# A change to a kernel

A Trainium2 kernel in Tile for eight cores. Each change is traced through the code before it is run; then its result is given, and at the end why.

## The inputs

From the reference program:

~~~python
D_MODEL = 1024
BATCH = 1
SEQ = 512
DEPTH = 2
N_A_LAYERS = DEPTH // 2
N_B_LAYERS = DEPTH - N_A_LAYERS
D_SSM = D_MODEL
SSM_GROUP = 16
N_GROUPS = D_SSM // SSM_GROUP
STATE = 64
N_HEADS = 16
HEAD_DIM = 64
D_ATT = N_HEADS * HEAD_DIM
D_FF = 2816
CONV_W = 3
Q_BLOCK = 128
EPS = 1e-6
DT_MIN = 1e-3
DT_MAX = 1e-1
kernel_name = "yoco_s5_stickbreaking_convffn"
_drawn_inputs = setup_float32
def setup_float32(seed: int = 0) -> dict:
    key = jax.random.key(0)
    ks = jax.random.split(key, 24)
    f32 = jnp.float32
    nrm = lambda k, shape, s: jax.random.normal(k, shape, f32) * s
    n_idx = jnp.arange(STATE, dtype=f32)
    return {
        "x": jax.random.normal(ks[0], (BATCH, SEQ, D_MODEL), f32),
        "norm_mix": 1.0 + nrm(ks[1], (DEPTH, D_MODEL), 0.02),
        "norm_ffn": 1.0 + nrm(ks[2], (DEPTH, D_MODEL), 0.02),
        "norm_kv": 1.0 + nrm(ks[3], (D_MODEL,), 0.02),
        "norm_final": 1.0 + nrm(ks[4], (D_MODEL,), 0.02),
        "ssm_w_in": nrm(ks[5], (N_A_LAYERS, D_MODEL, D_SSM), D_MODEL ** -0.5),
        "ssm_a_re": -0.5 * jnp.exp(nrm(ks[6], (N_A_LAYERS, N_GROUPS, STATE), 0.05)),
        "ssm_a_im": math.pi * n_idx + nrm(ks[7], (N_A_LAYERS, N_GROUPS, STATE), 0.01),
        "ssm_log_dt": jax.random.uniform(ks[8], (N_A_LAYERS, N_GROUPS), f32,
                                         minval=math.log(DT_MIN), maxval=math.log(DT_MAX)),
        "ssm_b_re": nrm(ks[9], (N_A_LAYERS, N_GROUPS, STATE, SSM_GROUP), (2 * SSM_GROUP) ** -0.5),
        "ssm_b_im": nrm(ks[10], (N_A_LAYERS, N_GROUPS, STATE, SSM_GROUP), (2 * SSM_GROUP) ** -0.5),
        "ssm_c_re": nrm(ks[11], (N_A_LAYERS, N_GROUPS, SSM_GROUP, STATE), (2 * STATE) ** -0.5),
        "ssm_c_im": nrm(ks[12], (N_A_LAYERS, N_GROUPS, SSM_GROUP, STATE), (2 * STATE) ** -0.5),
        "ssm_d": nrm(ks[13], (N_A_LAYERS, N_GROUPS, SSM_GROUP), 1.0),
        "ssm_w_glu": nrm(ks[14], (N_A_LAYERS, D_SSM, 2 * D_MODEL), D_SSM ** -0.5),
        "kv_w": nrm(ks[15], (D_MODEL, 2 * D_ATT), D_MODEL ** -0.5),
        "attn_w_q": nrm(ks[16], (N_B_LAYERS, D_MODEL, D_ATT), D_MODEL ** -0.5),
        "attn_w_o": nrm(ks[17], (N_B_LAYERS, D_ATT, D_MODEL), D_ATT ** -0.5),
        "ffn_w_up": nrm(ks[18], (DEPTH, D_MODEL, 2 * D_FF), D_MODEL ** -0.5),
        "ffn_conv_w": nrm(ks[19], (DEPTH, CONV_W, 1, D_FF), CONV_W ** -0.5),
        "ffn_conv_b": nrm(ks[20], (DEPTH, D_FF), 0.01),
        "ffn_w_down": nrm(ks[21], (DEPTH, D_FF, D_MODEL), D_FF ** -0.5),
    }
def setup_float32(seed=0):
    import zlib
    import numpy as np
    out = dict(_drawn_inputs(seed))
    spreads = {}
    factors = {'norm_mix': 5.397,
     'norm_ffn': 2.792,
     'norm_kv': 5.365,
     'norm_final': 2.871,
     'ssm_a_re': 8.0,
     'ssm_b_re': 3.203,
     'ssm_b_im': 3.168,
     'ssm_c_re': 3.215,
     'ssm_c_im': 3.161,
     'ffn_conv_b': 8.0}
    for name, (base, spread) in spreads.items():
        noise = np.random.default_rng([zlib.crc32(name.encode()), seed]).standard_normal(out[name].shape)
        drawn = base * np.exp(spread * noise) if base else spread * noise
        out[name] = __import__('jax').numpy.asarray(drawn.astype(out[name].dtype))
    for name, factor in factors.items():
        out[name] = (out[name] * factor).astype(out[name].dtype)
    return out
def setup_inputs():
    return {k: jnp.asarray(v).astype(jnp.bfloat16) for k, v in setup_float32(0).items()}
~~~

## The kernel

This version passes the check below. Parts that the changes do not touch are left out, as marked.

~~~python
import math
from contextlib import ExitStack
import numpy as np
import concourse.bass as bass
from concourse import mybir
G8 = [list(range(8))]
ACT = mybir.ActivationFunctionType
ALU = mybir.AluOpType
BF = mybir.dt.bfloat16
F32 = mybir.dt.float32
HF = mybir.dt.float16
AX8 = ("core_a", "core_b", "hbm")
TWO_PI = 6.2831845
MAGIC = 12582912.0
def input_shard_spec():
    return {
        "ssm_w_in": (None, None, AX8),
        "ssm_a_re": (None, AX8, None),
        "ssm_a_im": (None, AX8, None),
        "ssm_log_dt": (None, AX8),
        "ssm_b_re": (None, AX8, None, None),
        "ssm_b_im": (None, AX8, None, None),
# ... lines 23 to 30 left out
def _consts():
# ... lines 32 to 46 left out
    kv = np.tile(np.arange(9)[None, :], (128, 1))
    cv = np.tile((8 * np.arange(64))[None, :], (128, 1))
# ... lines 49 to 54 left out
def kernel(tc, ins, outs):
# ... lines 56 to 60 left out
    NF = f32_np.shape[1]
    pid = nc.sync.partition_id()
    with tc.sbuf_pool(name="sb", bufs=1) as sb:
        def T(shape, dt, name, tag=None, bufs=1):
            if tag is None:
                return sb.tile(shape, dt, name=name)
            return sb.tile(shape, dt, name=name, tag=tag, bufs=bufs)
        ET = mybir.EngineType
        cur = [None, None]
        stack = ExitStack()
        def scratch(name, engines=()):
            stack.close()
            if name:
                cur[0] = stack.enter_context(tc.sbuf_pool(name=name, bufs=1, reuse_waits="tile"))
                cur[1] = stack.enter_context(tc.psum_pool(name="p" + name, bufs=1, reuse_waits="tile"))
                stack.enter_context(tc.manual_schedule(engines=set(engines)))
        scratch("sc1", (ET.Pool, ET.SP, ET.PE, ET.DVE, ET.Activation))
        def S(shape, dt, name, tag=None, bufs=1):
            if tag is None:
                return cur[0].tile(shape, dt, name=name)
            return cur[0].tile(shape, dt, name=name, tag=tag, bufs=bufs)
        def PS(tag, shape=(128, 512), dt=F32, bufs=None):
            return cur[1].tile(list(shape), dt, name=tag, tag=tag, bufs=bufs or {"mm": 6, "acc": 2, "tr": 2, "b4": 1}[tag])
        V, A, P, TE, SY = nc.vector, nc.scalar, nc.gpsimd, nc.tensor, nc.sync
# ... lines 85 to 110 left out
        CA = [S([128, 9, 4, 48], HF, f"CA{i}") for i in range(2)]
        mm_ = [S([128, 8, 64], HF, f"m{i}") for i in range(2)]
        rho = S([128, 8, 64], F32, "rho")
        V.memset(rho[:, :, 0:1], 0.0)
        for i in range(2):
            V.memset(CA[i][:, :, :, 16:32], 0.0)
            V.memset(mm_[i][:, :, 0:1], 0.0)
        A.dma_start(out=rowsA[0:8, :], in_=ins["ssm_a_re"][0].unsqueeze(1).to_broadcast([8, 2, 64]))
        A.dma_start(out=rowsA[8:16, :], in_=ins["ssm_a_im"][0].unsqueeze(1).to_broadcast([8, 2, 64]))
        A.dma_start(out=rowsN[:], in_=ins["norm_mix"].rearrange("l (k c) -> (l k) c", c=128))
        A.activation(warm[:], warm[:], ACT.Exp)
        P.dma_start(out=cb[:, 0:384], in_=b16_d[:, 0:384])
        P.dma_start(out=ldt[:], in_=ins["ssm_log_dt"][:, :].to_broadcast([128, 8]))
        for h in range(2):
            SY.dma_start(out=x0[32 * h:32 * h + 32, :], in_=ins["x"][0, bass.ds(pid * 32 + 256 * h, 32), :])
        P.dma_start(out=cf[:, 0:143], in_=f32_d[:, 0:143])
        bre = ins["ssm_b_re"][0].rearrange("g p h -> p g h")
        bim = ins["ssm_b_im"][0].rearrange("g p h -> p g h")
        P.dma_start(out=cnat[:, 0:64], in_=ins["ssm_c_re"][0].rearrange("g h p -> (g h) p"))
        P.dma_start(out=cnat[:, 64:128], in_=ins["ssm_c_im"][0].rearrange("g h p -> (g h) p"))
# ... lines 131 to 136 left out
        def after(d, gate):
            tc.add_manual_dep(d.ins, gate, mybir.DependencyInfo(mybir.DependencyClass.Sync, mybir.DependencyReason.DATA), reason="keeps the queue free for an exchange")
        def load_rest(gate):
# ... lines 140 to 146 left out
            SY.dma_start(out=xtok[:], in_=ins["x"][0].rearrange("(b p) c -> p b c", p=128)[:, :, bass.ds(pid * 128, 128)])
            def load_row(dst, src, eng=SY):
                for j in range(4):
                    eng.dma_start(out=dst[32 * j:32 * j + 32, :], in_=src[256 * j:256 * j + 256].unsqueeze(0).to_broadcast([32, 256]))
            def load_up(l, v, gate=None):
                src = ins["ffn_w_up"][l].rearrange("(k p) c -> p k c", p=128)
                for k, n in ((0, 2), (2, 1), (3, 2), (5, 1), (6, 2)):
                    d = SY.dma_start(out=wup[l][:, k:k + n, v, :], in_=src[:, k:k + n, bass.ds(pid * 352 + 2816 * v, 352)])
                    if gate is not None:
                        after(d, gate)
                        gate = None
            def load_down(l, gate=None):
                for i in range(3):
                    n = 128 if i < 2 else 96
                    for c in range(0, 1024, 512):
                        d = SY.dma_start(out=wdn[l][0:n, i, c:c + 512], in_=ins["ffn_w_down"][l, 128 * i:128 * i + n, c:c + 512])
                        if gate is not None:
                            after(d, gate)
                            gate = None
# ... lines 166 to 171 left out
            def load_q(gate):
                kvs = ins["kv_w"].rearrange("(k p) c -> p k c", p=128)
                qsrc = ins["attn_w_q"][0].rearrange("(k p) c -> p k c", p=128)
                for k in range(0, 8, 2):
                    d = SY.dma_start(out=wq[:, k:k + 2, :], in_=qsrc[:, k:k + 2, :])
                    if k == 0:
                        after(d, gate)
                    SY.dma_start(out=wkv[:, k:k + 2, 0, :], in_=kvs[:, k:k + 2, bass.ds(pid * 128, 128)])
                    SY.dma_start(out=wkv[:, k:k + 2, 1, :], in_=kvs[:, k:k + 2, bass.ds(pid * 128 + 1024, 128)])
                SY.dma_start(out=cb[:, 384:1024], in_=b16_d[:, 384:1024])
                load_o(0, 5)
            def load_o(k0, k1, gate=None):
                for k in range(k0, k1):
                    for c in range(0, 1024, 512):
                        d = SY.dma_start(out=wo[:, k, c:c + 512], in_=ins["attn_w_o"][0, 128 * k:128 * k + 128, c:c + 512])
                        if gate is not None:
                            after(d, gate)
                            gate = None
# ... lines 190 to 193 left out
        def allgather(src, name, n, tag=None, dt=HF, stream=None):
            dst = S([128, 8, n], dt, name, tag, 3)
            with tc.collective(replica_groups=G8, shared_outs=[dst[:]], sems=1, stream=stream) as cc:
                inc = cc.remote_dma_broadcast_einops(dst[:], src, remote_sem=cc.sems[0], repeat="R p f -> S p R f")
                cc.wait_inc(cc.sems[0], inc, acquire=[dst[:]])
            return dst
        def alltoall(src, shape, pattern, name, sizes=None, tag=None, stream=None):
            dst = S(shape, HF, name, tag, 1)
            with tc.collective(replica_groups=G8, shared_outs=[dst[:]], sems=1, stream=stream) as cc:
                inc = cc.remote_dma_broadcast_einops(dst[:], src, remote_sem=cc.sems[0], rearrange=pattern, sizes=sizes)
                cc.wait_inc(cc.sems[0], inc, acquire=[dst[:]])
            return dst
        R, RN = T([128, 16], F32, "R"), T([128, 16], F32, "RN")
# ... lines 207 to 214 left out
        def late_rows():
            pt = PS("tr")
            TE.matmul(pt[:, 0:8], rowsB[:, :], ident[0:8, 0:8], start=True, stop=True)
            V.tensor_copy(R2[:], pt[:, 0:8])
            pt = PS("tr")
            for i in range(3):
                n = 128 if i < 2 else 96
                TE.matmul(pt[0:n, 8 * i:8 * i + 8], crow[:, 128 * i:128 * i + n], ident[0:8, 0:8], start=True, stop=True, skip_group_check=True)
            V.tensor_copy(cwt[:, 0:2, :], pt[:, 0:16].rearrange("p (a b) -> p a b", a=2))
            V.tensor_copy(cwt[0:96, 2, :], pt[0:96, 16:24])
        def heat(n, tag="tr"):
            wt = PS(tag)
            for _ in range(n):
                TE.matmul(wt[:, 0:384], ident, cb[:, 0:384], start=True, stop=True)
        sq, f_, am, p1, p2 = (S([128, 2, 8], F32, n) for n in ("sq", "f", "am", "p1", "p2"))
        den = S([128, 8], F32, "den")
        araim = R[:, 0:16].rearrange("p (v g) -> p v g", v=2)
        shk, shc = [128, 9, 8], [128, 8, 64]
        angk, rdk, mag = (S(shk, F32, n) for n in ("angk", "rdk", "mag"))
        angc, rdc = S(shc, F32, "angc"), S(shc, F32, "rdc")
        kb = kvec.unsqueeze(2).to_broadcast(shk)
        V.memset(mag[:, 0], 1.0)
        prn = PS("acc")
        TE.matmul(prn[:, 0:16], rowsN[:, :], ident[0:16, 0:16], start=True, stop=True)
        dt_ = S([128, 8], F32, "dt_")
        A.activation(dt_[:], ldt[:], ACT.Exp)
        ar, th = S([128, 8], F32, "ar"), S([128, 8], F32, "th")
        V.tensor_tensor(ar[:], are, dt_[:], ALU.mult)
        A.activation(mag[:, 1], ar[:], ACT.Exp)
        V.tensor_copy(RN[:], prn[:, 0:16])
        V.scalar_tensor_tensor(th[:], aim, 1.0 / (2 * math.pi), dt_[:], op0=ALU.mult, op1=ALU.mult)
        V.tensor_tensor(angk[:], th[:].unsqueeze(1).to_broadcast(shk), kb, ALU.mult)
        V.tensor_tensor(mag[:, 2], mag[:, 1], mag[:, 1], ALU.mult)
        V.tensor_scalar(rdk[:], angk[:], MAGIC, MAGIC, op0=ALU.add, op1=ALU.subtract)
        V.tensor_tensor(mag[:, 3:5], mag[:, 1:3], mag[:, 2:3].to_broadcast([128, 2, 8]), ALU.mult)
        V.tensor_tensor(angk[:], angk[:], rdk[:], ALU.subtract)
        def cos_sin(ang, shape, name, dt=F32):
            cs = S([shape[0], 2] + shape[1:], dt, "cs" + name)
            ab = S(shape, F32, "ab" + name)
            A.activation(cs[:, 1], ang[:], ACT.Sin, scale=TWO_PI)
            A.activation(ab[:], ang[:], ACT.Abs)
            A.activation(cs[:, 0], ab[:], ACT.Sin, scale=-TWO_PI, bias=hpi)
            return cs
        csk = cos_sin(angk, shk, "k")
        pt = PS("tr")
        for b in range(8):
            TE.matmul(pt[:, 64 * b:64 * b + 64], x0[:, 128 * b:128 * b + 128], ident[0:64, 0:64], start=True, stop=True, skip_group_check=True)
        heat(5, "acc")
        h0T = [T([128, 8, 32], HF, f"h0T{h}") for h in range(2)]
        h0g = [S([128, 8, 256], HF, f"h0g{h}") for h in range(2)]
        rb0, rc0 = S([128, 8, 64], HF, "rb0"), S([128, 64], HF, "rc0")
        for h in range(2):
            V.tensor_tensor(h0T[h][:], pt[:, 0:512].rearrange("p (b h t) -> p h b t", b=8, h=2)[:, h],
                            g_nm0.unsqueeze(2).to_broadcast([128, 8, 32]), ALU.mult)
        V.tensor_copy(cnat[:, 128:192], cnat[:, 0:64])
        ptc = PS("tr")
        for v in range(2):
            TE.matmul(ptc[:, 128 * v:128 * v + 128], cnat[:, 64 * v:64 * v + 128], ident, start=True, stop=True, skip_group_check=True)
        heat(5)
        ss0, jk0 = S([64, 4], F32, "ss0"), S([64, 1024], HF, "jk0")
        XYc = S([128, 2, 8, 16], HF, "XYc")
        ARI, ARh, ARx = S([128, 2, 9, 8], F32, "ARI"), S([128, 2, 9, 8], HF, "ARh"), S([128, 2, 8, 8, 16], HF, "ARx")
        m1, m2 = (S([128, 2, 8, 16], F32, f"bm{i}") for i in range(2))
        with tc.collective(replica_groups=G8, shared_outs=[h0g[0][:], h0g[1][:], rb0[:]], sems=3) as cc:
            incs = [cc.remote_dma_broadcast_einops(h0g[h][:], h0T[h][:].rearrange("p k t -> p (k t)"), remote_sem=cc.sems[h],
                                                   repeat="R p f -> S p R f") for h in range(2)]
            P.tensor_tensor(angc[:], th[:].unsqueeze(2).to_broadcast(shc), cvec.unsqueeze(1).to_broadcast(shc), ALU.mult)
            V.tensor_tensor(mag[:, 5:9], mag[:, 1:5], mag[:, 4:5].to_broadcast([128, 4, 8]), ALU.mult)
            V.tensor_tensor(sq[:], araim, araim, ALU.mult)
            V.tensor_tensor(den[:], sq[:, 0], sq[:, 1], ALU.add)
            V.reciprocal(den[:], den[:])
            A.activation(jk0[:], x0[:], ACT.Square, accum_out=ss0[:, 0:1])
            V.tensor_tensor(ARI[:], csk[:], mag[:].unsqueeze(1).to_broadcast([128, 2, 9, 8]), ALU.mult)
            A.copy(ARx[:, 0], ARI[:, 0, 0:8, :].unsqueeze(3).to_broadcast([128, 8, 8, 16]))
            V.tensor_scalar(am[:, 0], ARI[:, 0, 1, :], 1.0, None, op0=ALU.subtract)
            V.tensor_copy(am[:, 1], ARI[:, 1, 1, :])
            V.tensor_tensor(p1[:], am[:], are.unsqueeze(1).to_broadcast([128, 2, 8]), ALU.mult)
            V.tensor_tensor(p2[:], am[:], aim.unsqueeze(1).to_broadcast([128, 2, 8]), ALU.mult)
            V.tensor_scalar(ss0[:, 2:3], ss0[:, 0:1], 1.0 / 1024, 1e-6, op0=ALU.mult, op1=ALU.add)
            P.tensor_tensor(ss0[:, 3:4], ss0[:, 2:3], mhalf[0:64], ALU.pow)
            V.tensor_tensor(f_[:, 0], p1[:, 0], p2[:, 1], ALU.add)
            V.tensor_tensor(f_[:, 1], p1[:, 1], p2[:, 0], ALU.subtract)
            V.tensor_tensor(f_[:], f_[:], den[:].unsqueeze(1).to_broadcast([128, 2, 8]), ALU.mult)
            V.tensor_scalar(rdc[:], angc[:], MAGIC, MAGIC, op0=ALU.add, op1=ALU.subtract)
            P.tensor_tensor(angc[:], angc[:], rdc[:], ALU.subtract)
            V.tensor_scalar(bst[:, 1], bst[:, 1], nsgn, None, op0=ALU.mult)
            V.tensor_copy(ARh[:], ARI[:])
            A.activation(XYc[:, 0].rearrange("p g h -> p (g h)"), ptc[:, 0:128], ACT.Copy, scale=sgn)
            A.mul(XYc[:, 1].rearrange("p g h -> p (g h)"), ptc[:, 128:256], -1.0)
            A.copy(ARx[:, 1], ARI[:, 1, 0:8, :].unsqueeze(3).to_broadcast([128, 8, 8, 16]))
            prb = PS("acc")
            TE.matmul(prb[:, 0:64], ss0[:, 3:4].to_broadcast([64, 128]), cf[0:64, 79:143], start=True, stop=True)
            for mt, v in ((m1, 0), (m2, 1)):
                V.tensor_tensor(mt[:], bst[:], f_[:, v, :].unsqueeze(1).unsqueeze(3).to_broadcast([128, 2, 8, 16]), ALU.mult)
            gate = V.tensor_copy(rc0[:], prb[:, 0:64])
            incs.append(cc.remote_dma_broadcast_einops(rb0[:], rc0[:], remote_sem=cc.sems[2], repeat="R p f -> S p R f"))
            for t, sm_, n_ in zip((h0g[0], h0g[1], rb0), cc.sems, incs):
                cc.wait_inc(sm_, n_, acquire=[t[:]])
        load_row, load_up, load_down, load_q, load_o = load_rest(gate.ins.name)
        XY = S([128, 2, 8, 16], HF, "XY")
        V.tensor_tensor(XY[:, 0], m1[:, 0], m2[:, 1], ALU.add)
        V.tensor_tensor(XY[:, 1], m1[:, 1], m2[:, 0], ALU.subtract)
        def ks(a, k):
            return a.unsqueeze(1).to_broadcast([128, k, 8, 16])
        def kg(v, k):
            return ARh[:, v, 0:k, :].unsqueeze(3).to_broadcast([128, k, 8, 16])
        c1, c2 = S([128, 9, 8, 16], HF, "c1"), S([128, 9, 8, 16], HF, "c2")
        P.tensor_tensor(c1[:], ks(XYc[:, 0], 9), kg(0, 9), ALU.mult)
        P.tensor_tensor(c2[:, 0:7], ks(XYc[:, 1], 7), kg(1, 7), ALU.mult)
        csc = cos_sin(angc, shc, "c", HF)
        cosT, sinT = csc[:, 0], csc[:, 1]
        q1, q2 = (S([128, 8, 8, 16], HF, n) for n in ("q1", "q2"))
        us, use = S([128, 8, 64], HF, "us"), S([128, 8, 2, 64], HF, "use")
        upp = [None, None]
        def umm(h):
            upp[h] = PS("acc")
            h0v = h0g[h][:].rearrange("p r (k t) -> p k r t", k=8)
            for k in range(8):
                TE.matmul(upp[h][:, 0:256].rearrange("p (r t) -> p r t", r=8), win[:, k, :], h0v[:, k], start=(k == 0), stop=(k == 7), skip_group_check=True)
        def us_norm(h):
            V.tensor_tensor(us[:, :, 32 * h:32 * h + 32].rearrange("p r (R c) -> p r R c", R=8),
                            upp[h][:, 0:256].rearrange("p (R c r) -> p r R c", R=8, r=8),
                            rb0[:, :, 32 * h:32 * h + 32].rearrange("p R (c r) -> p r R c", r=8), ALU.mult)
        V.tensor_tensor(q1[:], ks(XY[:, 0], 8), ARx[:, 0], ALU.mult)
        V.tensor_tensor(q2[:], ks(XY[:, 1], 8), ARx[:, 1], ALU.mult)
        umm(0)
        us_norm(0)
        umm(1)
        us_norm(1)
        def xtr():
            px = PS("tr")
            for b in range(4):
                TE.matmul(px[:, 128 * b:128 * b + 128], xtok[:, b, :], ident, start=True, stop=True, skip_group_check=True)
            A.copy(xT[:], px[:])
        W = S([128, 8, 192], HF, "W")
        ptw = [PS("tr", (128, 4, 128)) for _ in range(2)]
        for q in (q1, q2):
            for k in range(8):
                TE.matmul(ptw[k // 4][:, k % 4, :], q[:, k].rearrange("p g h -> p (g h)"), ident,
                          start=(q is q1 and k % 4 == 0), stop=(q is q2), skip_group_check=True)
        V.tensor_scalar(use[:, :, 0, :], us[:], mev, None, op0=ALU.mult)
        V.tensor_scalar(use[:, :, 1, :], us[:], mod_, None, op0=ALU.mult)
        A.copy(W[:, 0:4, 0:128], ptw[0][:])
        A.copy(W[:, 4:8, 0:128], ptw[1][:])
        V.tensor_scalar(W[:, 0:4, 128:192], ptw[0][:, :, 0:64], -1.0, None, op0=ALU.mult)
        V.tensor_scalar(W[:, 4:8, 128:192], ptw[1][:, :, 0:64], -1.0, None, op0=ALU.mult)
        V.tensor_tensor(c2[:, 7:9], ks(XYc[:, 1], 2), ARh[:, 1, 7:9, :].unsqueeze(3).to_broadcast([128, 2, 8, 16]), ALU.mult)
        pB = PS("b4", (128, 4, 512))
        def heatb(n):
            for _ in range(n):
                TE.matmul(pB[:, 3, 256:512], ident, cb[:, 0:256], start=True, stop=True, skip_group_check=True)
        heatb(4)
        for v in range(2):
            for r in (4, 5, 6, 7, 0, 1, 2, 3):
                for gp in range(4):
                    o = pB[:, gp, 0:256].rearrange("p (v e c) -> p v e c", v=2, e=2)[:, v]
                    TE.matmul(o, W[32 * gp:32 * gp + 32, 7 - r, 64 * v:64 * v + 128], use[32 * gp:32 * gp + 32, r],
                              start=(r == 4), stop=(r == 3), skip_group_check=True)
        for eng, e, k0, k1 in ((P, 1, 4, 9), (V, 0, 0, 9), (V, 1, 0, 4)):
            eng.tensor_tensor(CA[0][:, k0:k1, :, 32 * e:32 * e + 16],
                              c1[:, k0:k1].rearrange("p k (a e) h -> p k a e h", e=2)[:, :, :, e, :],
                              c2[:, k0:k1].rearrange("p k (a e) h -> p k a e h", e=2)[:, :, :, e, :], ALU.add)
        Bt, Bu, St = (S([128, 8, 64], HF, n) for n in ("Bt", "Bu", "St"))
        pv = pB[:, :, 0:256].rearrange("p g (v e c) -> p v g e c", e=2, v=2)
        A.copy(Bu[:].rearrange("p (g e) c -> p g e c", e=2), pv[:, 1])
        Kd, Kj = S([128, 128], HF, "Kd"), S([128, 8, 2, 16], HF, "Kj")
        dcf = S([128, 1], F32, "dcf")
        A.copy(dcf[:], dcol[:])
        A.mul(Kd[:], ident, dcf[:])
        P.tensor_copy(rho[:, :, 1:64], mag[:, 8, :].unsqueeze(2).to_broadcast([128, 8, 63]))
        yp = PS("acc")
        def heaty(n):
            for _ in range(n):
                TE.matmul(yp[:, 0:256], ident, cb[:, 0:256], start=True, stop=True, skip_group_check=True)
        heaty(4)
        pk = PS("acc")
        pkv = pk[:, 0:256].rearrange("p (j e h) -> p j e h", j=8, e=2)
        for gp in range(4):
            TE.matmul(pkv[32 * gp:32 * gp + 32], XY[:, 0, 2 * gp:2 * gp + 2, :].rearrange("p g h -> p (g h)"),
                      CA[0][:, 0:8, gp, :].rearrange("p k (e h) -> p k e h", e=3)[:, :, 0:3:2, :], start=True, stop=True, skip_group_check=True)
        for e, mk in enumerate((mev, mod_)):
            A.mul(Kj[:, :, e, :], pkv[:, :, e, :], mk)
        P.dma_start(out=cf[:, 143:399], in_=f32_d[:, 143:399])
        ypv = yp[:].rearrange("p (r c) -> p r c", r=8)
        def kpart(j):
            for gp in range(4):
                g = slice(32 * gp, 32 * gp + 32)
                TE.matmul(ypv[g, j:8, :], Kj[g, j].rearrange("p e h -> p (e h)"), us[g, 0:8 - j, :], start=False, stop=False, skip_group_check=True)
        for kk in range(0, 9, 3):
            px = PS("tr", (128, 3, 4, 2, 16))
            for e in range(2):
                TE.matmul(px[:, :, :, e, :], perm, CA[0][:, kk:kk + 3, :, 32 * e:32 * e + 16], start=(e == 0), stop=True, skip_group_check=True)
            if kk == 0:
                heaty(1)
            o = CA[1][:, kk:kk + 3, :, :]
            for e in range(2):
                A.copy(o[:, :, :, 32 * e:32 * e + 16], px[:, :, :, e, :])
            if kk == 3:
                heaty(2)
                TE.matmul(ypv[:], Kd[:], us[:], start=True, stop=False, skip_group_check=True)
                kpart(0)
        for j in range(1, 8):
            kpart(j)
        gl = T([128, 1], F32, "gl")
        A.activation(gl[:], warm[:], ACT.Gelu_apprx_tanh)
        V.tensor_tensor(Bt[:].rearrange("p (g e) c -> p g e c", e=2), pv[:, 0], cosT.rearrange("p (g e) c -> p g e c", e=2), ALU.mult)
        V.tensor_tensor(Bu[:], Bu[:], sinT, ALU.mult)
        V.tensor_tensor(Bt[:], Bt[:], Bu[:], ALU.add)
        V.tensor_tensor_scan(St[:].rearrange("p g c -> p (g c)"), rho[:].rearrange("p g c -> p (g c)"),
                             Bt[:].rearrange("p g c -> p (g c)"), 0.0, ALU.mult, ALU.add)
        for i, tb in enumerate((cosT, sinT)):
            V.tensor_tensor(mm_[i][:, :, 1:64], tb[:, :, 0:63], St[:, :, 0:63], ALU.mult)
        for i in range(2):
            for r in range(8):
                for e in range(2):
                    for gp in range(4):
                        TE.matmul(ypv[32 * gp:32 * gp + 32, r, :], CA[i][:, r + 1, gp, 16 * e:16 * e + 32],
                                  mm_[i][:, 2 * gp + e, :], start=False, stop=(i == 1 and e == 1), skip_group_check=True)
        ysb = [T([128, 256], HF, f"ysb{h}") for h in range(2)]
        yg = [T([128, 8, 256], HF, f"yg{h}") for h in range(2)]
        with tc.collective(replica_groups=G8, shared_outs=[y[:] for y in yg], sems=2, stream=1) as cc:
            incs = []
            for h in range(2):
                gate = A.activation(ysb[h][:].rearrange("p (c r) -> p c r", r=8), yp[:].rearrange("p (r h c) -> p h c r", r=8, h=2)[:, h], ACT.Gelu_apprx_tanh)
                incs.append(cc.remote_dma_broadcast_einops(yg[h][:], ysb[h][:], remote_sem=cc.sems[h], repeat="R p f -> S p R f"))
            for h in range(2):
                cc.wait_inc(cc.sems[h], incs[h], acquire=[yg[h][:]])
        xtr()
        heat(12)
        scratch("sc2", (ET.Pool, ET.SP, ET.PE, ET.DVE, ET.Activation))
        xs, xps = [None, None], [None, None]
        wqs, wks, wvs = (T([128, 8, 128], HF, n) for n in ("wqs", "wks", "wvs"))
        def fold():
            P.tensor_scalar(g_nm1, g_nm1, 0.125, None, op0=ALU.mult)
            P.tensor_tensor(wqs[:], wq[:], g_nm1.unsqueeze(2).to_broadcast([128, 8, 128]), ALU.mult)
            P.tensor_tensor(wks[:], wkv[:, :, 0, :], g_kv.unsqueeze(2).to_broadcast([128, 8, 128]), ALU.mult)
        def foldv(k0, k1, eng=None):
            if eng is not None:
                eng.tensor_tensor(wvs[:, k0:k1], wkv[:, k0:k1, 1, :], g_kv[:, k0:k1].unsqueeze(2).to_broadcast([128, k1 - k0, 128]), ALU.mult)
                return
            for k in range(k0, k1):
                A.mul(wvs[:, k, :], wkv[:, k, 1, :], g_kv[:, k:k + 1])
        def rowpack(lhs, w, base, pz, c0):
            for k in range(8):
                for j in range(4):
                    TE.matmul(pz[32 * j:32 * j + 32, c0:c0 + 256], lhs(k), w[:, k, base + 256 * j:base + 256 * j + 256],
                              start=False, stop=(k == 7), skip_group_check=True)
        gz, sqs, hbs, hv, rss, nts, rbs, gates = {}, {}, {}, {}, {}, {}, {}, {}
        hkf, xas, sls, xgs = {}, {}, {}, {}
        def glu(h):
            for v in (1, 0):
                gz[h, v] = PS("mm")
                for k in range(8):
                    TE.matmul(gz[h, v][:, 0:256], wg[:, k, v, :], yg[h][:, k, :], start=(k == 0), stop=(k == 7), skip_group_check=True)
        def glu2(h):
            sg = T([128, 256], F32, f"sg{h}")
            A.activation(sg[:], gz[h, 1][:, 0:256], ACT.Tanh, scale=0.5)
            V.scalar_tensor_tensor(sg[:], sg[:], 1.0, gz[h, 0][:, 0:256], op0=ALU.add, op1=ALU.mult)
            xa = T([128, 256], HF, f"xa{h}")
            V.scalar_tensor_tensor(xa[:], sg[:], gcf[:], xTg[:, 256 * h:256 * h + 256], op0=ALU.mult, op1=ALU.add)
            x1 = T([128, 256], HF, f"x1{h}")
            V.scalar_tensor_tensor(x1[:], sg[:], 0.5, xT[:, 256 * h:256 * h + 256], op0=ALU.mult, op1=ALU.add)
            xas[h] = x1, xa
        def asend(h, mid=None):
            x1, xa = xas[h]
            ga, sl = S([128, 8, 256], HF, f"ga{h}", "gx", 3), S([128, 8, 2], F32, f"sl{h}")
            xgs[h] = xg = T([128, 8, 32], HF, f"xg{h}")
            ssl = S([128, 2], F32, f"ssl{h}")
            with tc.collective(replica_groups=G8, shared_outs=[ga[:], sl[:], xg[:]], sems=3, stream=h) as cc:
                i0 = cc.remote_dma_broadcast_einops(ga[:], xa[:], remote_sem=cc.sems[0], repeat="R p f -> S p R f")
                sqx = S([128, 256], BF, f"sqx{h}", "sqx", 1)
                A.activation(sqx[:], x1[:], ACT.Square)
                if mid is not None:
                    mid()
                pt = PS("tr")
                for b in range(2):
                    TE.matmul(pt[:, b:b + 1], sqx[:, 128 * b:128 * b + 128], onef[:], start=True, stop=True, skip_group_check=True)
                V.tensor_copy(ssl[:], pt[:, 0:2])
                i1 = cc.remote_dma_broadcast_einops(sl[:], ssl[:], remote_sem=cc.sems[1], repeat="R p f -> S p R f")
                i2 = cc.remote_dma_broadcast_einops(xg[:], x1[:].rearrange("p (s t) -> p s t", s=8), remote_sem=cc.sems[2], rearrange="R p S f -> S p R f")
                cc.wait_inc(cc.sems[0], i0, acquire=[ga[:]])
                cc.wait_inc(cc.sems[1], i1, acquire=[sl[:]])
                cc.wait_inc(cc.sems[2], i2, acquire=[xg[:]])
            sls[h] = sl
            hkf[h] = lambda k: ga[:, k, :].rearrange("p (r t) -> p r t", r=8)
        ars = {}
        def ars1(h):
            ar = S([128, 4], F32, f"ar{h}")
            rh = S([128, 2], HF, f"arh{h}")
            V.tensor_reduce(ar[:, 0:2], sls[h][:].rearrange("p r b -> p b r"), mybir.AxisListType.X, ALU.add)
            V.tensor_scalar(ar[:, 0:2], ar[:, 0:2], 1.0 / 1024, 1e-6, op0=ALU.mult, op1=ALU.add)
            P.tensor_tensor(rh[:], ar[:, 0:2], mhalf.to_broadcast([128, 2]), ALU.pow)
            ars[h] = rh
        def ars2(h):
            pr = PS("tr")
            for b in range(2):
                TE.matmul(pr[:, 128 * b:128 * b + 128], ars[h][:, b:b + 1].to_broadcast([128, 128]), ident, start=True, stop=True, skip_group_check=True)
            rb = S([128, 256], HF, f"rba{h}")
            gates["rb", h] = A.copy(rb[:], pr[:, 0:256])
            rbs[h] = rb[:]
        def res(h, sm, l, m):
            if l:
                TE.matmul(sm[:, 0:256], m, xs[h][:], start=True, stop=False, skip_group_check=True)
                return
            for r in range(8):
                TE.matmul(sm[32 * (r // 2):32 * (r // 2) + 32, 128 * (r % 2):128 * (r % 2) + 128], xgs[h][:, r, :], ident,
                          start=(r % 2 == 0), stop=False, skip_group_check=True)
        def nsq(h, name):
            junk = S([128, 256], HF, "junk" + name, "junk", 2)
            ss = T([128, 1], F32, "ss" + name)
            d = A.activation(junk[:], xps[h][:, 0:256], ACT.Square, accum_out=ss[:])
            if name[0] in "cd":
                after(d, gates["xh" + name].ins.name)
            sqs[h] = ss
        def nsqv(h, name):
            junk = S([128, 256], F32, "jv" + name, "jv", 1)
            sqs[h] = ss = T([128, 1], F32, "ss" + name)
            V.tensor_tensor_reduce(junk[:], hbs[h][:], hbs[h][:], 1.0, 0.0, ALU.mult, ALU.add, ss[:])
        xts = {}
        def ncast(h, name, gain=None):
            xh = T([128, 256], HF, "xh" + name)
            if gain is None:
                gates["xh" + name] = V.tensor_copy(xh[:], xps[h][:, 0:256])
                xs[h] = xh
            else:
                gates["xh" + name] = V.tensor_tensor(xh[:], xps[h][:, 0:256], gain[:], ALU.mult)
            hbs[h] = xh
        def ntr(h):
            pt = PS("tr", (128, 1024), HF)
            for b in range(2):
                TE.transpose(pt[:, 128 * b:128 * b + 128], hbs[h][:, 128 * b:128 * b + 128], ident)
            xts[h] = T([128, 256], HF, f"xt{h}", f"xt{h}", 2)
            gates["xt", h] = A.copy(xts[h][:], pt[:, 0:256])
        def nsel(h, name, n=32):
            pt = PS("tr")
            TE.matmul(pt[:, 0:1], sel32, sqs[h][:], start=True, stop=True)
            nt = T([128, 2], F32, "nt" + name)
            V.tensor_scalar(nt[:, 0:1], pt[:, 0:1], 1.0 / 1024, 1e-6, op0=ALU.mult, op1=ALU.add)
            nts[h] = nt
        def npow(h):
            P.tensor_tensor(nts[h][:, 1:2], nts[h][:, 0:1], mhalf, ALU.pow)
            rss[h] = nts[h][:, 1:2]
        def nsend(h, name, mid=None):
            g, rb = S([128, 8, 256], HF, "g" + name, "gx", 3), S([128, 8, 32], HF, "rb" + name, "rb", 3)
            rc = S([128, 32], HF, "rc" + name, "rc", 2)
            with tc.collective(replica_groups=G8, shared_outs=[g[:], rb[:]], sems=2, stream=h) as cc:
                i0 = cc.remote_dma_broadcast_einops(g[:], xts[h][:], remote_sem=cc.sems[0], repeat="R p f -> S p R f")
                npow(h)
                gv = g[:].rearrange("p r (b j t) -> p r j b t", b=2, j=4)
                hkf[h] = lambda k: gv[:, :, k // 2, k % 2, :]
                rbs[h] = rb[:].rearrange("p r t -> p (r t)")
                if mid is not None:
                    mid()
                pr = PS("tr")
                TE.matmul(pr[:, 0:32], rss[h][0:32].to_broadcast([32, 128]), sel32[0:32, 0:32], start=True, stop=True)
                gates["rc" + name] = V.tensor_copy(rc[:], pr[:, 0:32])
                i1 = cc.remote_dma_broadcast_einops(rb[:], rc[:], remote_sem=cc.sems[1], repeat="R p f -> S p R f")
                cc.wait_inc(cc.sems[0], i0, acquire=[g[:]])
                cc.wait_inc(cc.sems[1], i1, acquire=[rb[:]])
        def hk(h, k):
            return hkf[h](k)
        gprev = [None] * 3
        acts, parts, rvs, sms = {}, {}, {}, {}
        gus, acs, gss = {}, {}, {}
        def table(func):
            return A.activation(gl[:], warm[:], func)
        def upmm(l, h, i, v, ks=range(8)):
            n = 128 if i < 2 else 96
            if (l, h, i, v) not in gus:
                gus[l, h, i, v] = PS("mm")
            for k in ks:
                TE.matmul(gus[l, h, i, v][0:n, 0:256].rearrange("p (r t) -> p r t", r=8),
                          wup[l][:, k, v, 128 * i:128 * i + n], hk(h, k),
                          start=(k == 0), stop=(k == 7), skip_group_check=True)
        def upe(l, h, i):
            n = 128 if i < 2 else 96
            gs = S([128, 258], F32, f"gs{l}{h}{i}", "gs", 6)
            if h == 0:
                V.memset(gs[0:n, 0:2], 0.0)
            else:
                V.tensor_copy(gs[0:n, 0:2], gss[l, 0, i][0:n, 256:258])
            V.tensor_tensor(gs[0:n, 2:258], gus[l, h, i, 0][0:n, 0:256], rbs[h][0:n], ALU.mult)
            gss[l, h, i] = gs
        def upg(l, h, i):
            upmm(l, h, i, 0)
            upe(l, h, i)
        def upc1(l, h, i):
            n = 128 if i < 2 else 96
            acs[l, h, i] = ac = S([128, 256], F32, f"ac{l}{h}{i}", "ac", 4)
            A.activation(ac[0:n], gss[l, h, i][0:n, 2:258], ACT.Identity, scale=cwt[0:n, i, 3 * l + 2:3 * l + 3], bias=cwt[0:n, i, 6 + l:7 + l])
        def upv2(l, h, i):
            n = 128 if i < 2 else 96
            gs, ac = gss[l, h, i], acs[l, h, i]
            for tap in (1, 0):
                V.scalar_tensor_tensor(ac[0:n], gs[0:n, tap:tap + 256], cwt[0:n, i, 3 * l + tap:3 * l + tap + 1], ac[0:n], op0=ALU.mult, op1=ALU.add)
        urs = {}
        def upu(l, h, i):
            if (l, h, i) in urs:
                return
            n = 128 if i < 2 else 96
            u = S([128, 256], F32, f"ur{l}{h}{i}", "ur", 3)[0:n, :]
            if l == 0 and h == 1 and i == 0 or i == 2:
                V.tensor_tensor(u, gus[l, h, i, 1][0:n, 0:256], rbs[h][0:n], ALU.mult)
            else:
                A.copy(u, gus[l, h, i, 1][0:n, 0:256])
                P.tensor_tensor(u, u, rbs[h][0:n], ALU.mult)
            urs[l, h, i] = u
        def ups(l, h, i):
            n = 128 if i < 2 else 96
            if (l, h, i, 1) in gus and not (l == 0 and h == 1 and i == 0 or i == 2):
                upu(l, h, i)
            A.activation(acs[l, h, i][0:n], acs[l, h, i][0:n], ACT.Silu)
        def upc2(l, h, i):
            upv2(l, h, i)
            ups(l, h, i)
        def upc(l, h, i):
            upc1(l, h, i)
            upc2(l, h, i)
        def upm(l, h, i):
            n = 128 if i < 2 else 96
            at = S([128, 256], HF, f"at{l}{h}{i}", "at", 6)
            upu(l, h, i)
            u = urs[l, h, i]
            gates[l, h, i] = V.tensor_tensor(at[0:n].rearrange("p (a s t) -> p s a t", a=2, s=8),
                            acs[l, h, i][0:n].rearrange("p (s a t) -> p s a t", s=8, a=2),
                            u.rearrange("p (s a t) -> p s a t", s=8, a=2), ALU.mult)
            acts[l, h, i] = at
        def up(l, h, i):
            upg(l, h, i)
            upmm(l, h, i, 1)
            upc(l, h, i)
            upm(l, h, i)
        pds = {}
        def dmm(l, h, c, a, i):
            n = 128 if i < 2 else 96
            TE.matmul(pds[l, h, c, a][:], acts[l, h, i][0:n, 128 * a:128 * a + 128],
                      wdn[l][0:n, i, 512 * c:512 * c + 512], start=(i == 0), stop=(i == 2), skip_group_check=True)
        def dms(l, h, c, a, i):
            n = 128 if i < 2 else 96
            TE.matmul(pds[l, h, c, a][:].rearrange("p (j c) -> p j c", j=4), acts[l, h, i][0:n, 128 * a:128 * a + 128],
                      wdn[l][0:n, i, :].rearrange("p (j s c) -> p s j c", j=4, s=2)[:, c], start=(i == 0), stop=(i == 2), skip_group_check=True)
        def down1(l, h, c0=None):
            for c in range(2) if c0 is None else (c0,):
                for a in range(2):
                    pds[l, h, c, a] = PS("mm")
                    for i in range(2):
                        dms(l, h, c, a, i)
        def downs(l, h, stream=1):
            dst = [S([128, 8, 128], HF, f"rv{l}{h}{c}", f"rvs{c}", 1) for c in range(2)]
            rvs[l, h] = dst
            own = [S([128, 4, 2, 128], HF, f"pt{l}{h}{c}", f"pt{c}", 1) for c in range(2)]
            with tc.collective(replica_groups=G8, shared_outs=[d[:] for d in dst], sems=2, stream=stream) as cc:
                incs = []
                for c in range(2):
                    for a in range(2):
                        dms(l, h, c, a, 2)
                        eng = V.tensor_copy if a else A.copy
                        gates["pt", l, h] = eng(own[c][:, :, a, :], pds[l, h, c, a][:].rearrange("p (j c) -> p j c", j=4))
                    incs.append(cc.remote_dma_broadcast_einops(dst[c][:], own[c][:].rearrange("p j a c -> p (j a c)"), remote_sem=cc.sems[c],
                                                               rearrange="R (S t) (q c) -> S (q t) R c", sizes={"q": 8, "t": 16}))
                for c in range(2):
                    cc.wait_inc(cc.sems[c], incs[c], acquire=[dst[c][:]])
        def summs(l, h, early=None):
            m = tjp if l else ident
            xps[h] = sm = PS("mm")
            res(h, sm, l, m)
            if early is not None:
                early()
            for c in range(2):
                for r in range(8):
                    TE.matmul(sm[:, 128 * c:128 * c + 128], m, rvs[l, h][c][:, r, :], start=False, stop=(r == 7), skip_group_check=True)
        def down2(l, h, c, own=None):
            if own is not None:
                part = own[:].rearrange("p (j a) c -> p j a c", a=2)
            else:
                if c == 0:
                    parts[l, h] = S([128, 4, 2, 256], HF, f"part{l}{h}", "part", 2)
                part = parts[l, h][:, 2 * c:2 * c + 2]
            for a in range(2):
                dmm(l, h, c, a, 2)
                eng = V.tensor_copy if a else A.copy
                eng(part[:, :, a, :], pds[l, h, c, a][:].rearrange("p (j c) -> p j c", j=2))
        def down(l, h, c):
            for a in range(2):
                pds[l, h, c, a] = PS("mm")
                for i in range(2):
                    dmm(l, h, c, a, i)
            down2(l, h, c)
        def send(l, h):
            rvs[l, h] = alltoall(parts[l, h][:].rearrange("p j a c -> p (j a c)"), [128, 8, 256], "R (S t) (q c) -> S (q t) R c",
                                 f"rv{l}{h}", sizes={"q": 8, "t": 16}, tag="rv", stream=h)
        def summ(l, h):
            xps[h] = sm = PS("mm")
            res(h, sm, l, ident)
            for r in range(8):
                TE.matmul(sm[:, 0:256], ident, rvs[l, h][:, r, :], start=False, stop=(r == 7), skip_group_check=True)
        kT = T([128, 512], HF, "kT")
        vv = T([128, 4, 128], HF, "vv")
        qTs, zs, Ls, vTs, ops, obs = {}, {}, {}, {}, {}, {}
        def proj(h, w, pz, c0, ks=range(8)):
            for k in ks:
                TE.matmul(pz[:, c0:c0 + 256].rearrange("p (r t) -> p r t", r=8), w[:, k, :], hk(h, k),
                          start=(k == 0), stop=(k == 7), skip_group_check=True)
        def qproj(h, mid=None):
            qp = PS("mm")
            proj(h, wqs, qp, 0, range(0, 4))
            if mid is not None:
                mid()
            proj(h, wqs, qp, 0, range(4, 8))
            qTs[h] = T([128, 256], HF, f"qT{h}")
            gates["q", h] = V.tensor_tensor(qTs[h][:], qp[:, 0:256], rbs[h], ALU.mult)
        def kproj(h):
            kp = PS("mm")
            proj(h, wks, kp, 0)
            V.tensor_tensor(kT[:, 256 * h:256 * h + 256], kp[:, 0:256], rbs[h], ALU.mult)
        def vproj(h, ks=range(8)):
            if h not in vps:
                vps[h] = PS("mm")
            proj(h, wvs, vps[h], 0, ks)
        vps = {}
        def vev(h):
            vTs[h] = T([128, 256], HF, f"vT{h}")
            V.tensor_tensor(vTs[h][:], vps[h][:, 0:256], rbs[h], ALU.mult)
        def vtr(h):
            if h == 0:
                vev(h)
            pt = PS("tr", (128, 1024), HF)
            for a in range(2):
                TE.transpose(pt[:, 128 * a:128 * a + 128], vTs[h][:, 128 * a:128 * a + 128], ident)
            V.tensor_copy(vv[:, 2 * h:2 * h + 2, :], pt[:, 0:256].rearrange("p (a c) -> p a c", a=2))
        def diag2(ap):
            return ap.rearrange("p (b c) -> p b c", c=128)[:, 0::2, :]
        def score(h, n, q):
            smm(h, n, q)
            sL(h, n, q)
        def smm(h, n, q):
            z = PS("mm")
            zs[h, n, q] = z
            dg = q == h
            wd = 384 if dg else 512
            s0 = 256 * q
            kk = kT[64 * n:64 * n + 64, :]
            qq = qTs[h][64 * n:64 * n + 64, :]
            TE.matmul(z[:, 0:256], kk[:, s0:s0 + 128], qq, start=True, stop=True, skip_group_check=True)
            TE.matmul(z[:, 256:wd], kk[:, s0 + 128:s0 + 256], qq[:, 128:256] if dg else qq, start=False, stop=True, skip_group_check=True)
        def sL(h, n, q):
            wd = 384 if q == h else 512
            nm = f"{h}{n}{q}"
            L = S([128, 512], HF, "L" + nm, "L", 6)
            A.activation(L[:, 0:wd], zs[h, n, q][:, 0:wd], ACT.Softplus)
            Ls[h, n, q] = L
        def maskL(h, n):
            L = Ls[h, n, h]
            if True:
                V.scalar_tensor_tensor(diag2(L[:, 0:384]), diag2(L[:, 0:384]), 60000.0, cmask.unsqueeze(1).to_broadcast([128, 2, 128]), op0=ALU.min, op1=ALU.mult)
# ... lines 770 to 773 left out
            def acc(o, w, r):
                TE.matmul(o, w, r, start=False, stop=True, skip_group_check=True)
# ... lines 776 to 788 left out
        def apply(h, n, q, w, first, last):
            if (h, 0) not in ops:
                ops[h, 0] = PS("tr")
            o = ops[h, 0][64 * n:64 * n + 64, :]
            vn = vv[:, :, 64 * n:64 * n + 64]
            TE.matmul(o[:, 0:256], vn[:, 2 * q, :], w[:, 0:256], start=first, stop=False, skip_group_check=True)
            if q == h:
                TE.matmul(o[:, 128:256], vn[:, 2 * q + 1, :], w[:, 256:384], start=False, stop=last, skip_group_check=True)
            else:
                TE.matmul(o[:, 0:256], vn[:, 2 * q + 1, :], w[:, 256:512], start=False, stop=last, skip_group_check=True)
        def osend(h):
            ob = T([128, 8, 32], HF, f"ob{h}")
            V.tensor_copy(ob[:], ops[h, 0][:, 0:256].rearrange("p (s t) -> p s t", s=8))
            obs[h] = alltoall(ob[:], [128, 8, 32], "R p S f -> S p R f", f"og{h}", stream=h)
        def oproj(h):
            xps[h] = wp = PS("mm")
            TE.matmul(wp[:, 0:256], ident, xs[h][:], start=True, stop=False, skip_group_check=True)
            rowpack(lambda k: obs[h][:, k, :], wo, 0, wp, 0)
        def x3(h):
            xs[h] = T([128, 256], HF, f"x3{h}")
            A.copy(xs[h][:], xps[h][:, 0:256])
        fin = {}
        def nfin(h):
            pt = PS("tr")
            TE.matmul(pt[:, 0:1], sel4, sqs[h][:], start=True, stop=True)
            nt = T([128, 2], F32, f"ntd{h}")
            V.tensor_scalar(nt[:, 0:1], pt[:, 0:1], 1.0 / 1024, 1e-6, op0=ALU.mult, op1=ALU.add)
            P.tensor_tensor(nt[:, 1:2], nt[:, 0:1], mhalf, ALU.pow)
            rss[h] = nt[:, 1:2]
# ... lines 818 to 843 left out
            def cols(c):
                return V.tensor_tensor(fy[c][:], sms[c][:, 0:128], gfin[:, 128 * c:128 * c + 128], ALU.mult)
            def square(c):
                return A.activation(junk[:], sms[c][:, 0:128], ACT.Square, accum_out=sss[c][:])
# ... lines 848 to 869 left out
            def mul(r):
                o, g = fo[:, r], gy[:, r] if h == 0 else gy[:, :, r, :]
                if h:
                    o = o.rearrange("p (c f) -> p c f", c=2)
                if r < 6:
                    V.tensor_scalar(o, g, gr[:, r:r + 1], None, op0=ALU.mult)
                else:
                    A.mul(o, g, gr[:, r:r + 1])
            def store(r):
                return (A if r == 7 else SY).dma_start(out=dst[:, r - 1:r + 1], in_=fo[:, r - 1:r + 1])
# ... lines 880 to 896 left out
        def fa(l, h, i):
            upmm(l, h, i, 0)
            upe(l, h, i)
            upc1(l, h, i)
        def fb(l, h, i):
            upv2(l, h, i)
            ups(l, h, i)
# ... lines 904 to 951 left out
        def mid():
            down1(0, 1)
            ups(0, 1, 2)
            table(ACT.Softplus)
            upm(0, 1, 2)
# ... lines 957 to 976 left out
        def mid():
            w[0] = weigh(0, 0, 0)
            w[1] = weigh(0, 1, 0)
            table(ACT.Softplus)
            vtr(0)
        nsend(1, "b1", mid)
        w0, w1 = w[0], w[1]
        def mid():
            apply(0, 0, 0, w0, True, True)
            apply(0, 1, 0, w1, True, True)
            osend(0)
# ... lines 988 to 1009 left out
        def mid():
            x3(0)
            table(ACT.Exp)
            w[0, 1] = weigh(1, 0, 1)
            w[1, 1] = weigh(1, 1, 1)
            vtr(1)
# ... lines 1016 to 1042 left out
        def mid():
            fb(1, 0, 1)
            fa(1, 0, 2)
            upmm(1, 0, 2, 1)
            upm(1, 0, 1)
# ... lines 1048 to 1063 left out
        def mid():
            down1(1, 1, 0)
            fb(1, 1, 2)
            nfin(0)
            down1(1, 1, 1)
            upm(1, 1, 2)
# ... lines 1070 to 1078 left out
~~~

## The check

Each version is built for the chip and then run in the instruction-level simulator with its race detector on. The run must end, and the outputs must be finite and agree with the reference within bounds. A version can fail by a data race, a semaphore race, a deadlock, NaN or inf, wrong values, a read of memory that it has not written, or a refusal by the build. The simulator fills memory that was never written with NaN and refuses most reads of bytes that still belong to an earlier tile. Tile gives a tile its slot at its first write; tiles of one tag take their slots in the order in which the code first writes them, while other ready work may be reordered; a deadlock over slots is found when the kernel is built.

## Change 1, to the kernel above

~~~diff
--- before.py
+++ after.py
@@ -420,8 +420,9 @@
         V.tensor_tensor(Bt[:].rearrange("p (g e) c -> p g e c", e=2), pv[:, 0], cosT.rearrange("p (g e) c -> p g e c", e=2), ALU.mult)
         V.tensor_tensor(Bu[:], Bu[:], sinT, ALU.mult)
         V.tensor_tensor(Bt[:], Bt[:], Bu[:], ALU.add)
-        V.tensor_tensor_scan(St[:].rearrange("p g c -> p (g c)"), rho[:].rearrange("p g c -> p (g c)"),
-                             Bt[:].rearrange("p g c -> p (g c)"), 0.0, ALU.mult, ALU.add)
+        for eng, g in ((P, slice(6, 8)), (V, slice(0, 6))):
+            eng.tensor_tensor_scan(St[:, g].rearrange("p g c -> p (g c)"), rho[:, g].rearrange("p g c -> p (g c)"),
+                                   Bt[:, g].rearrange("p g c -> p (g c)"), 0.0, ALU.mult, ALU.add)
         for i, tb in enumerate((cosT, sinT)):
             V.tensor_tensor(mm_[i][:, :, 1:64], tb[:, :, 0:63], St[:, :, 0:63], ALU.mult)
         for i in range(2):
~~~

### Trace

1. The diff has one hunk. The single Vector scan over all of `St`, `rho` and `Bt` (each [128, 8, 64]) becomes two scans: Pool on groups 6 to 7, then Vector on groups 0 to 5. `St` and `Bt` are fp16 and `rho` is fp32. No PSUM bank, collective semaphore, pool tag or tile is added.

2. Coverage. `slice(6, 8)` covers flat columns 384 to 511, or 128 per partition. `slice(0, 6)` covers columns 0 to 383, or 384 per partition. The sum is 512 = 8 × 64, with no overlap and no gap. Each slice is contiguous, so `"p g c -> p (g c)"` is one plain run. Within each scan the output and both inputs have equal counts. This meets the rule that a Vector program must write exactly the promised number of elements.

3. Does the cut lose carried state? The scan computes state = rho × state + Bt, starting at 0.0. `V.memset(rho[:, :, 0:1], 0.0)` zeroes column 0 of every group, and `P.tensor_copy(rho[:, :, 1:64], ...)` fills the other 63.
   - Group 0, c=0: 0 × 0 + Bt.
   - Group 5, c=63: mag8 × state + Bt, the last element of the Vector part.
   - Group 6, c=0: formerly 0 × (state of group 5) + Bt, now 0 × 0.0 + Bt. The value is the same for finite state.
   - Group 7, c=0: reset again inside the Pool part; c=63 ends it.

   The recurrence never crossed a group, so the split keeps every value.

4. Who writes the Pool inputs? `Bt` is last written by `V.tensor_tensor(Bt[:], Bt[:], Bu[:], ALU.add)` on Vector, directly before. Pool now reads it across engines. The access is to a named Tile buffer, outside any critical section, so the dependency tracker supplies a semaphore wait. `manual_schedule` names Pool among its engines; it fixes order, and no hand-written wait was attached to the removed scan.

5. `rho` on Pool: columns 1 to 63 come from an earlier Pool copy and column 0 from a Vector memset. Could Q7 cores run ahead of one another? The Trainium skill's page "GPSIMD Engine Reference" warns about a Pool instruction reading partitions that a different core wrote. Here the copy and the scan both work partition by partition, so core k reads its own partitions 16k to 16k+15. The cross-core hazard does not arise. The Vector memset is a tracked cross-engine write from much earlier.

6. Readers of `St`: `V.tensor_tensor(mm_[i][:, :, 1:64], tb[:, :, 0:63], St[:, :, 0:63], ALU.mult)` for i = 0 and 1 reads all eight groups. Groups 0 to 5 have a Vector producer and groups 6 to 7 now have a Pool producer. The read overlaps both writes of the same tile, so Tile gives it an edge to each. Both halves are written before the first read, leaving no NaN fill.

7. Could the queues form a cycle? Before the new scan, Pool has the `CA[0]` addition, the `rho` copy and the issue of the DMA for `cf[:, 143:399]`, none of which needs `St`. The Pool scan waits for the Vector addition. The Vector scan does not wait for Pool; the first `mm_` product does. After it, the printed Pool work includes `fold()` and later exchanges, which Vector reaches after this point. The edges run Vector to Pool to Vector and all point forward.

8. Port sharing: the Vector scan has two SBUF inputs and the Pool scan reads SBUF. The SBUF page makes that an exclusive lock, so the later one blocks until the first ends. This delays an instruction and does not corrupt it. All operands start at partition 0, so the different-quadrant Vector hang has no A instruction here.

9. Is a scan legal on Pool? All three operands lie in SBUF, so the ban on PSUM is kept. Starts are aligned: group 6 begins at byte 768 in fp16 and 1536 in fp32. The mixed dtypes are those of the old scan. No other printed line runs a scan on Pool; its compute is `tensor_tensor`, `tensor_scalar` and `tensor_copy`. The Trainium skill does not say whether Pool takes `tensor_tensor_scan`. A refusal by the build remains a real possibility, unsupported by any printed line.

10. Forecast: data, order and coverage all close. The riskiest new access is the Pool write of `St[:, 6:8]` beside the Vector readers; the tracked `St[:, :, 0:63]` read closes it, and the zero column of `rho` closes the values. The main residual risk is engine support for the scan, ending in H. A pass is forecast with limited confidence.

Verdict before the run: it passes the check (chance of passing: 54 in 100).

### Result

The version was refused by the build.

~~~text
ValueError: I-524: Engine Pool is invalid for TensorScalarPtr instruction. Must be DVE. A tensor_tensor_scan runs only on the Vector engine (DVE), and the compiler refuses the program. Use nc.vector.tensor_tensor_scan
~~~

## Why change 1 failed

Another version passed the same check. Against the failing version:

~~~diff
--- before.py
+++ after.py
@@ -420,9 +420,8 @@
         V.tensor_tensor(Bt[:].rearrange("p (g e) c -> p g e c", e=2), pv[:, 0], cosT.rearrange("p (g e) c -> p g e c", e=2), ALU.mult)
         V.tensor_tensor(Bu[:], Bu[:], sinT, ALU.mult)
         V.tensor_tensor(Bt[:], Bt[:], Bu[:], ALU.add)
-        for eng, g in ((P, slice(6, 8)), (V, slice(0, 6))):
-            eng.tensor_tensor_scan(St[:, g].rearrange("p g c -> p (g c)"), rho[:, g].rearrange("p g c -> p (g c)"),
-                                   Bt[:, g].rearrange("p g c -> p (g c)"), 0.0, ALU.mult, ALU.add)
+        V.tensor_tensor_scan(St[:].rearrange("p g c -> p (g c)"), rho[:].rearrange("p g c -> p (g c)"),
+                             Bt[:].rearrange("p g c -> p (g c)"), 0.0, ALU.mult, ALU.add)
         for i, tb in enumerate((cosT, sinT)):
             V.tensor_tensor(mm_[i][:, :, 1:64], tb[:, :, 0:63], St[:, :, 0:63], ALU.mult)
         for i in range(2):
@@ -517,7 +516,7 @@
             if l:
                 TE.matmul(sm[:, 0:256], m, xs[h][:], start=True, stop=False, skip_group_check=True)
                 return
-            for r in range(8):
+            for r in (0, 2, 4, 6, 1, 3, 5, 7):
                 TE.matmul(sm[32 * (r // 2):32 * (r // 2) + 32, 128 * (r % 2):128 * (r % 2) + 128], xgs[h][:, r, :], ident,
                           start=(r % 2 == 0), stop=False, skip_group_check=True)
         def nsq(h, name):
~~~

The message comes from the loop `for eng, g in ((P, slice(6, 8)), (V, slice(0, 6))):`. On its first trip `eng` is `P`, that is `nc.gpsimd`, so `eng.tensor_tensor_scan(...)` is issued on Pool for groups 6 and 7. The scan is emitted as a `TensorScalarPtr` instruction, and the compiler accepts that scan on the Vector engine only: "Engine Pool is invalid for TensorScalarPtr instruction. Must be DVE." One such instruction is enough to refuse the whole kernel, whatever its operands hold. The deciding rule comes from the message.

The operands are not the cause. The two slices cover 128 + 384 = 512 columns per partition, and the zero column of `rho` restarts each group, so the split itself keeps the recurrence.

Hunk 1 of the repair removes the loop and restores the single `V.tensor_tensor_scan` over all of `St`, `rho` and `Bt`. No scan is left on Pool, so the fault is cured and not merely silenced. Hunk 2 only reorders the eight matmuls in `res`, which the message does not concern.

On a chip. The build refuses this version, so no program exists and nothing reaches a chip.

The trace in hindsight. Step 9 reached the right place and closed it the wrong way. It noted "No other printed line runs a scan on Pool", then called a refusal "unsupported by any printed line" and let step 10 forecast a pass. Engine support was assumed without a line that shows it. Two things leaned towards a refusal: the only scan in the printed kernel is on `V`, and the printed Pool compute is `tensor_tensor`, `tensor_scalar` and `tensor_copy`. The Vector page names `tensor_tensor_scan` among the instructions whose operands the back end checks, but the same list has `tensor_tensor`, which this kernel runs on Pool. The question was open and should not have been closed as a pass.

The counts in steps 2 and 3 and the byte offsets 768 and 1536 recount correctly. Steps 4 to 8 argue about ordering and ports for an instruction that is never built; that part is not run. One sentence of step 7 is false as written: "The Vector scan does not wait for Pool". That scan reads `rho[:, 0:6]`, whose columns 1 to 63 come from `P.tensor_copy(rho[:, :, 1:64], ...)`, so it waits for that earlier Pool copy, though not for the Pool scan. The edge points forward and makes no cycle.

To carry over. When a change moves an instruction to another engine, first check that the engine accepts that instruction at all. For `tensor_tensor_scan` the build accepts only the Vector engine.
